# A change to a kernel

A Trainium2 kernel in raw Bass. Each change is traced through the code before it is run; then its result is given, and at the end why.

## The inputs

From the reference program:

~~~python
D_MODEL = 1024
BATCH = 1
SEQ = 256
DEPTH = 2
CTX_LEN = 256
GRID_W = 64
EPS = 1e-6
MLA_HEADS = 4
MLA_Q_RANK = 256
MLA_KV_RANK = 128
MLA_NOPE = 64
MLA_ROPE = 32
MLA_V = 64
ROPE_BASE = 10000.0
Q_BLOCK = 128
NA_HEADS = 4
NA_DIM = 64
NA_KR = 8
NA_KC = 16
ML_HEADS = 4
ML_QK = 64
ML_V = 128
ML_CHUNK = 128
N_EXPERTS = 16
D_EXPERT = 1024
EC_FACTOR = 2
MLA_W = MLA_HEADS * MLA_V
NA_W = NA_HEADS * NA_DIM
ML_W = ML_HEADS * ML_V
IN_SIZES = (MLA_Q_RANK, MLA_KV_RANK, MLA_ROPE,
            NA_W, NA_W, NA_W,
            ML_HEADS * ML_QK, ML_HEADS * ML_QK, ML_W, ML_W, 4 * ML_HEADS,
            3 * D_MODEL)
D_IN = sum(IN_SIZES)
kernel_name = 'hybrid_mla_natten_mlstm_ecmoe_diffusion'
_drawn_inputs = setup_inputs
def setup_inputs(seed: int = 0) -> dict:
    key = jax.random.key(seed)
    ks = iter(jax.random.split(key, 32))
    nrm = lambda shape, scale: jax.random.normal(next(ks), shape, jnp.float32) * scale
    L, D = DEPTH, D_MODEL
    f_bias = jnp.linspace(3.0, 6.0, ML_HEADS)
    gate_base = jnp.concatenate([jnp.zeros(ML_HEADS), f_bias, jnp.zeros(ML_HEADS), f_bias])
    return {
        'x': nrm((BATCH, SEQ, D), 1.0),
        'c': nrm((BATCH, D), 1.0),
        'ctx': nrm((BATCH, CTX_LEN, D), 1.0),
        'c_ctx': nrm((D,), 1.0),
        'w_mod': nrm((L, D, 6 * D), 0.5 * D ** -0.5),
        'b_mod': nrm((L, 6 * D), 0.02),
        'g_pre1': 1.0 + nrm((L, D), 0.02),
        'g_post1': 1.0 + nrm((L, D), 0.02),
        'g_pre2': 1.0 + nrm((L, D), 0.02),
        'g_post2': 1.0 + nrm((L, D), 0.02),
        'w_in': nrm((L, D, D_IN), D ** -0.5),
        'g_q': 1.0 + nrm((L, MLA_Q_RANK), 0.02),
        'g_kv': 1.0 + nrm((L, MLA_KV_RANK), 0.02),
        'w_uq': nrm((L, MLA_Q_RANK, MLA_HEADS, MLA_NOPE + MLA_ROPE), MLA_Q_RANK ** -0.5),
        'w_ukv': nrm((L, MLA_KV_RANK, MLA_HEADS, MLA_NOPE + MLA_V), MLA_KV_RANK ** -0.5),
        'rpb': nrm((L, NA_HEADS, 2 * NA_KR - 1, 2 * NA_KC - 1), 0.1),
        'b_ml_gates': gate_base + nrm((L, 4 * ML_HEADS), 0.1),
        'g_ml': 1.0 + nrm((L, ML_W), 0.02),
        'w_br_mla': nrm((L, MLA_W, D), MLA_W ** -0.5),
        'w_br_na': nrm((L, NA_W, D), NA_W ** -0.5),
        'w_br_ml': nrm((L, ML_W, D), ML_W ** -0.5),
        'w_out': nrm((L, D, D), D ** -0.5),
        'w_router': nrm((L, D, N_EXPERTS), D ** -0.5),
        'w_e1': nrm((L, N_EXPERTS, D, D_EXPERT), D ** -0.5),
        'w_e3': nrm((L, N_EXPERTS, D, D_EXPERT), D ** -0.5),
        'w_e2': nrm((L, N_EXPERTS, D_EXPERT, D), D_EXPERT ** -0.5),
    }
def setup_inputs(seed=0):
    import zlib
    import numpy as np
    out = dict(_drawn_inputs(seed))
    spreads = {}
    factors = {'g_post2': 3.091, 'g_q': 7.716, 'g_kv': 2.715, 'rpb': 5.281}
    for name, (base, spread) in spreads.items():
        noise = np.random.default_rng([zlib.crc32(name.encode()), seed]).standard_normal(out[name].shape)
        drawn = base * np.exp(spread * noise) if base else spread * noise
        out[name] = jnp.asarray(drawn.astype(out[name].dtype))
    for name, factor in factors.items():
        out[name] = (out[name] * factor).astype(out[name].dtype)
    return out
~~~

## The kernel

This version passes the check below. Parts that the changes do not touch are left out, as marked.

~~~python
from contextlib import ExitStack
import numpy as np
import concourse.bass as bass
from concourse import mybir
F32 = mybir.dt.float32
ALU = mybir.AluOpType
ACT = mybir.ActivationFunctionType
AX = mybir.AxisListType
P = 128
D = 1024
KD = D // P
CTX = 256
SEQ = 256
T = CTX + SEQ
EPS = 1e-6
NEG = -1e30
GRID_W = 64
HEADS = 4
# ... lines 19 to 21 left out
QK = NOPE + ROPE
NA_KR, NA_KC = 8, 16
RPB_R, RPB_C = 2 * NA_KR - 1, 2 * NA_KC - 1
# ... lines 25 to 29 left out
SLOT = 2048
BLK = SLOT // KD
C_CQ, C_CKV, C_NQ, C_NK, C_NV = 0, 256, 416, 672, 928
C_MQ, C_MK, C_MV, C_MO, C_MG, C_BG = 1184, 1440, 1696, 2208, 2720, 2736
MOD_GROUPS = [(l, g) for l in range(2) for g in range(3)]
# ... lines 35 to 49 left out
        self.tq = slice(self.t0, T)
# ... lines 51 to 73 left out
def before(name, l):
    return LAYER0[name] * l
SUMMED = [{2: 6, 3: 15}, {5: 6}]
# ... lines 77 to 88 stand in the diff
    loads += [("in", layer, c, BLK) for c in (C_CQ, C_MO, C_MO + BLK)]
    loads += [("in", layer, C_BG + m * D, BLK) for m in range(3)]
    loads += [("branch", layer, jp) for jp in range(2)]
    for jp in range(KD // 2):
        for m in range(3):
            if jp:
                loads += [("in", layer, C_BG + m * D + jp * BLK, BLK)]
            step = 3 * jp + m
            for u in (2 * step - 1, 2 * step):
                loads += [("mod", *MOD_GROUPS[o], k) for o, k in mods_summed(layer, u)]
        if 1 <= jp < KD // 2 - 1:
            loads += [("branch", layer, jp + 1)]
    loads += [("out", layer, nb) for nb in range(D // BLK)]
    return loads
def ring_loads(layer):
    return [w for w in weight_loads(layer) if w[0] != "branch"]
PROJECTIONS = ["gate_parts", "mq0", "gate_rows", "mq1", "mk0", "mk1", *(f"mv{h}{t}" for h in range(2) for t in range(4)),
# ... lines 106 to 116 stand in the diff
        else:
            b = turn % 4
            turn += 1
        same = [i for i, c in enumerate(PROJECTION_BANK) if c == b]
        BANK_USED_BY.append(same[-1] if same else None)
# ... lines 122 to 129 stand in the diff
for _e in range(N_EXP + 1):
    if _e < N_EXP:
        EXPERT_LOADS += [(_e, m, q) for m in range(2) for q in range(4)]
# ... lines 133 to 168 left out
    order = [(w, None) for w in weight_loads(l)]
# ... lines 170 to 172 left out
    ring = [e for e in experts if e[1] not in SPARE[l]]
# ... lines 174 to 181 left out
def backbone(nc, x, c, ctx, c_ctx, w_mod, b_mod, g_pre1, g_post1, g_pre2, g_post2, w_in, g_q, g_kv, w_uq, w_ukv,
             rpb, b_ml_gates, g_ml, w_br_mla, w_br_na, w_br_ml, w_out, w_router, w_e1, w_e3, w_e2, rope, out):
    with ExitStack() as stack:
# ... lines 185 to 187 left out
        def sem(name):
            if name not in sems:
                sems[name] = stack.enter_context(nc.semaphore(name))
            return sems[name]
        layers = [Layer(0), Layer(1)]
        X = sb("X", 4, D)
        ring = sb("ring", SLOTS, SLOT)
        held = sb("held", SLOT)
        rows = sb("rows", 7, 512)
        mod_tmp, b_row, g_row = (rows[:, i, :] for i in (4, 5, 6))
# ... lines 198 to 214 left out
        cT = sb("cT", KD, 32)
        modT = sb("modT", 2, 3, 4, 4, 2)
        bml = sb("bml", 2)
        one_add = sb("one_add", 3)
# ... lines 219 to 224 left out
        def view(at, *dims):
            n = int(np.prod(dims))
            assert at + n <= ARENA, (at, dims)
            v = arena[:, at:at + n]
            if len(dims) == 1:
                return v
            names = "abcde"[:len(dims)]
            return v.rearrange(f"p ({' '.join(names)}) -> p {' '.join(names)}",
                               **{k: d for k, d in zip(names, dims)})
# ... lines 234 to 239 stand in the diff
        aT = {"mla": view(6144, 2, T), "na": view(7168, 2, T)}
        mq = view(8192, 2, T)
        mk = view(9216, 2, T)
# ... lines 243 to 263 left out
        nq = view(18448, 2, T)
        nk = view(19472, 2, T)
        nv = view(20496, 4, HEADS * 64)
# ... lines 267 to 312 left out
        ps = stack.enter_context(nc.psum_tensor("ps", [P, 8, 512], F32))
        COL_C, COL_GQ, COL_GKV, COL_GML = 0, 16, 20, 22
        def mod_col(l, vec, k, s):
            return modT[:, l, vec // 2, k % 4, 2 * (vec % 2) + k // 4, s:s + 1]
        SH1, SC1, GT1, SH2, SC2, GT2 = range(6)
# ... lines 318 to 322 left out
        def w_slot(n):
            s = SLOT_OF[n]
            return spare_slots[s] if isinstance(s, str) else ring[:, s, :]
# ... lines 326 to 328 left out
        used = sem("weights_used")
# ... lines 330 to 332 left out
        def _(sp):
            for s, src in ((1, x), (0, ctx)):
                sp.dma_start(X[:, 2 * s:2 * s + 2, :], src.rearrange("a (c p) d -> p (a c) d", p=P)).then_inc(sem("x_loaded"), 16)
            sp.dma_start(vrow[0:8, :], c.rearrange("a (k p) -> (a k) p", p=P)).then_inc(small, 16)
            sp.dma_start(vrow[8:16, :], c_ctx.rearrange("(k p) -> k p", p=P)).then_inc(small, 16)
            sp.dma_start(vrow[16:20, :], g_q.rearrange("l (k p) -> (l k) p", p=P)).then_inc(small, 16)
            sp.dma_start(vrow[20:22, :], g_kv).then_inc(small, 16)
            sp.dma_start(vrow[22:30, :], g_ml.rearrange("l (k p) -> (l k) p", p=P)).then_inc(small, 16)
            sp.dma_start(rope_t[64:96, :, :], rope).then_inc(small, 16)
            def spare_free(l, name):
                if name[:3] == "mix" and name[3:].isdigit():
                    sp.wait_ge(sem("mg_branch"), before("mg_branch", l) + 24)
                    if l == 0:
                        sp.wait_ge(sem("mod_part"), 3 * KD + 4 + int(name[3:]) + 1)
                elif name == "held":
                    if l:
                        sp.wait_ge(used, expert_load(0, *EXPERT_LOADS[26]) + 1)
                    else:
                        sp.wait_ge(sem("mg_branch"), 24)
                elif name == "ctx_rows":
                    sp.wait_ge(sem("h1_tr"), 2 * 2)
                elif name == "mixer_consts":
                    sp.wait_ge(sem("roped"), before("roped", l) + 1)
                    sp.wait_ge(sem("proj_ready"), pj_index(l, "v3") + 1)
                elif name == "old_rows":
                    sp.wait_ge(sem("mod_tr"), 6)
                elif name == "ya0":
                    if l:
                        sp.wait_ge(sem("merged"), before("merged", l) + KD)
                    else:
                        sp.wait_ge(sem("x_post1"), 2)
                elif name in ("ya1", "gains"):
                    sp.wait_ge(sem("x_post1"), before("x_post1", l) + layers[l].nt)
                elif name == "yg":
                    sp.wait_ge(sem("n2_rstd"), before("n2_rstd", l) + layers[l].nt)
                    sp.wait_ge(sem("mod_summed"), 4)
                elif name == "xst1":
                    sp.wait_ge(sem("logit_parts"), before("logit_parts", l) + 2)
                else:
                    sp.wait_ge(sem("wo_ready"), before("wo_ready", l) + 4 * layers[l].nt)
            def load(n, dst, src):
                if isinstance(SLOT_OF[n], str):
                    spare_free(0 if n < BASE[1] else 1, SLOT_OF[n])
                elif PREVIOUS[n] is not None:
                    sp.wait_ge(used, PREVIOUS[n] + 1)
                sp.dma_start(dst, src).then_inc(landed(n), 16)
            for l in range(2):
                n_ring, n_expert = BASE[l], BASE[l] + len(ring_loads(l))
                for (kind, lw, *a), j in issue_order(l):
                    if kind == "mod4":
                        sp.wait_ge(sem("mg_branch"), 24)
                        if a[0] >= 4:
                            sp.wait_ge(sem("mod_part"), 3 * KD + a[0] - 3)
# ... lines 386 to 390 left out
                    if kind == "branch":
                        jp = a[0]
                        if jp < 2:
                            sp.wait_ge(sem("attn_score"), before("attn_score", l) + len(layers[l].units) // 2 + 1)
                        else:
                            sp.wait_ge(sem("mg_branch"), before("mg_branch", l) + 6 * (jp - 1))
                        cols = slice(jp * BLK, (jp + 1) * BLK)
# ... lines 398 to 402 left out
                    if kind == "max":
                        L, half = layers[l], a[0]
                        if half == 0:
                            sp.wait_ge(sem("rows_ready"), before("rows_ready", l) + 1)
                            for d in range(2):
                                dst = maxima[l].rearrange("(h d) t -> d h t", d=2)[d][:, L.tq]
                                sp.dma_start(dst, R3[32 * d:32 * d + HEADS, 2, L.tq]).then_inc(sem("maxima_stored"), 16)
                            sp.wait_ge(sem("maxima_stored"), 32 * (l + 1))
# ... lines 411 to 416 stand in the diff
                        load(n, w_slot(n)[:, 0:KD * a[1]].rearrange("p (k n) -> p k n", k=KD),
                             w_in[lw, :, a[0]:a[0] + a[1]].rearrange("(k p) n -> p k n", p=P))
                    elif kind == "out":
                        load(n, w_slot(n).rearrange("p (k n) -> p k n", k=KD),
                             w_out[lw, :, a[0] * BLK:(a[0] + 1) * BLK].rearrange("(k p) n -> p k n", p=P))
                    else:
                        e, m, q = a
                        load(n, w_slot(n), (w_e1, w_e3, w_e2)[m][l, e].rearrange("(q p k) n -> q p (k n)", q=4, p=P)[q])
                    if j is None:
                        n_ring += 1
            for s in range(2):
                sp.wait_ge(sem("x_post2"), before("x_post2", 1) + s + 1)
                sp.dma_start(out[0, s * P:(s + 1) * P, :], X[:, 2 + s, :]).then_inc(sem("out_stored"), 16)
            sp.wait_ge(sem("out_stored"), 32)
        @block.gpsimd
        def _(pool):
            done = [0]
            def own(ins):
                done[0] += 1
                ins.then_inc(sem("pool_own"), 1)
                pool.wait_ge(sem("pool_own"), done[0])
# ... lines 438 to 449 left out
            def mod_rows_load(o):
                l, g = MOD_GROUPS[o]
                if o:
                    pool.wait_ge(sem("mod_row"), o)
# ... lines 454 to 468 left out
            def mod_rows_wait():
                pool.wait_ge(sem("mod_rows_loaded"), rows_loaded[0])
                pool.nop().then_inc(sem("mod_rows_ready"), 1)
# ... lines 472 to 537 left out
            def rel_bias(l):
                pool.wait_ge(sem("sc_ready"), before("sc_ready", l) + HEADS)
                for r in range(2):
                    for h in range(HEADS):
                        at = ((l * HEADS + h) * RPB_R + NA_KR - 1 - 2 - r) * RPB_C + NA_KC - GRID_W
                        src = bass.AP(rpb.tensor, at, [[1, GRID_W], [RPB_C, 6], [1, GRID_W]])
# ... lines 544 to 572 left out
            def token_sums():
                pool.wait_ge(sem("n1_lat"), KD)
                pool.wait_ge(sem("n1_ctx"), KD)
                own(pool.tensor_tensor(S1, A21, A22, ALU.add))
                own(subtract(S2, S1, A11))
                pool.wait_ge(sem("proj_ready"), pj_index(0, "q3") + 1)
                own(subtract(S3, A11, A21))
                pool.wait_ge(sem("proj_ready"), pj_index(0, "gate5") + 1)
                own(subtract(S4, A12, S2))
                pool.nop().then_inc(sem("token_sums"), 1)
            def weight_sums(n):
                load = gate_block(n)
                B11, B12, B21, B22 = quarters(w_slot(load))
                pool.wait_ge(landed(load), 16 * USE[load])
                if n:
                    pool.wait_ge(sem("products"), 7 * (n - 1) + 1 + PRODUCTS.index("P5"))
                subtract(T1, B12, B11).then_inc(sem("weight_sums"), 1)
                pool.wait_ge(sem("weight_sums"), 4 * n + 1)
                if n:
                    pool.wait_ge(sem("products"), 7 * (n - 1) + 1 + PRODUCTS.index("P6"))
                subtract(T2, B22, T1).then_inc(sem("weight_sums"), 1)
                pool.wait_ge(sem("weight_sums"), 4 * n + 2)
                if n:
                    pool.wait_ge(sem("products"), 7 * (n - 1) + 1 + PRODUCTS.index("P4"))
# ... lines 597 to 605 left out
            def router_weights(l):
                pool.wait_ge(sem("mg_branch"), before("mg_branch", l) + 24)
                pool.wait_ge(sem("router_loaded"), 64 * (l + 1))
                pool.wait_ge(sem("mod_col"), 6 if l else 3)
                pool.wait_ge(sem("proj_ready"), pj_index(l, "q3") + 1)
# ... lines 611 to 618 left out
            for l, L in enumerate(layers):
# ... lines 620 to 627 left out
                for g in range(GROUPS):
# ... lines 629 to 638 left out
                    if g == 0:
                        pool.wait_ge(used, expert_load(l, 3, 0, 3) + 1 if l else expert_load(l, 2, 0, 3) + 1)
# ... lines 641 to 647 left out
        def _(pe):
            taken = [0]
            def next_slot():
                n = taken[0]
                taken[0] += 1
                pe.wait_ge(landed(n), 16 * USE[n])
                return w_slot(n)
            def transpose(o, i, n):
                return pe.transpose(o, i, ident[0:n, 0:n])
# ... lines 657 to 667 stand in the diff
                if mods:
                    o, k = mods[-1]
                    pe.wait_ge(sem("mod_part"), KD * (o - 1) + k + 1)
                taken[0] += len(mods)
                return len(mods)
            def mod_sum(o, acc):
                pe.wait_ge(sem("mod_part"), KD * o)
                pe.wait_ge(sem("mod_row"), o)
                streams = mod_streams(o)
                for s in streams:
                    for j in range(4):
                        mm = pe.matmul(ps[32 * j:32 * j + 32, 6, :], pick[:, s, :], acc[s][:, 512 * j:512 * j + 512],
                                       start=s == streams[0], stop=s == 1, skip_group_check=True)
                mm.then_inc(sem("mod_summed"), 1)
            def merge_mods(l, u):
                if l == 0 and u == 7:
                    mod_turn(1)
                for o, first in SUMMED[l].items():
                    if u == first + KD:
# ... lines 687 to 692 stand in the diff
                pe.wait_ge(sem("mod_row"), o + 1)
                if o:
                    pe.wait_ge(sem("mod_col"), o)
                for b in range(4):
                    cols = slice(128 * b, 128 * b + 128) if g == 0 else paired(b)
                    mm = transpose(ps[:, 7, 128 * b:128 * b + 128], src[:, cols], P)
                mm.then_inc(sem("mod_tr"), 1)
# ... lines 700 to 708 left out
            pj = [0]
# ... lines 710 to 716 left out
            def project(l, name, o, pairs, release=False):
# ... lines 718 to 722 left out
                for k, (a, b) in enumerate(pairs):
                    mm = pe.matmul(o(ps[:, PROJECTION_BANK[i], :]), a, b, start=k == 0, stop=k == len(pairs) - 1)
                    if k == 0 and slot_done[0]:
                        mm.then_inc(used, slot_done[0])
                        slot_done[0] = 0
                mm.then_inc(sem("proj_ready"), 1)
                slot_done[0] += release
            def blk(w, n=BLK):
                return w[:, 0:KD * n].rearrange("p (k n) -> p k n", k=KD)
            def feature_major(l, name, w, j, tok, release):
                project(l, name, lambda b: b[:, tok],
                        [(w[:, k, j * P:(j + 1) * P], hT[:, k, tok]) for k in range(KD)], release)
            def token_major(l, name, w, t, release):
                project(l, name, lambda b: b[:, 0:BLK],
                        [(hT[:, k, t * P:(t + 1) * P], w[:, k, :]) for k in range(KD)], release)
            for l, L in enumerate(layers):
                tq = L.tq
                if l == 0:
                    pe.wait_ge(sem("ident_ready"), 1)
# ... lines 742 to 753 stand in the diff
                        for k in range(KD):
                            mm = pe.matmul(ps[:, post_bank(t) + k // 4, k % 4 * P:(k % 4 + 1) * P], X[:, t, k * P:(k + 1) * P],
                                           diag[:, t, :], start=True, stop=True)
                            if k % 4 == 3:
                                mm.then_inc(sem("h1_tr"), 1)
# ... lines 759 to 773 stand in the diff
                    pj[0] += 1
                    if BANK_USED_BY[i] is not None:
                        pe.wait_ge(sem("proj_taken"), BANK_USED_BY[i] + 1)
                    for k in range(KD):
                        b = k % 4
# ... lines 779 to 799 stand in the diff
                for r in range(2):
                    for t in range(4):
                        mm = transpose(ps[:, 4, 256 * r + 64 * t:256 * r + 64 * t + 64],
                                       R3[0:64, r, t * P:(t + 1) * P], 64)
                mm.then_inc(sem("rows_tr"), 1)
                for half in range(2):
                    w = blk(next_slot())
# ... lines 807 to 812 left out
                pe.wait_ge(sem("proj_taken"), pj[0])
# ... lines 814 to 892 left out
                    .then_inc(sem("proj_ready"), 1)
# ... lines 894 to 926 left out
                def score(i):
                    kind, h, t = L.units[i]
# ... lines 929 to 937 left out
                def turn(i):
                    kind, h, t = L.units[i]
# ... lines 940 to 946 left out
                def values(i):
                    kind, h, t = L.units[i]
# ... lines 949 to 972 left out
                            mm.then_inc(sem("proj_ready"), 1)
# ... lines 974 to 981 left out
                            pe.wait_ge(sem("mod_row"), 2)
# ... lines 983 to 999 left out
                def branch_product(u, wb):
                    jp, m, half = u // 6, u // 2 % 3, u % 2
                    cols = slice(half * P, (half + 1) * P)
                    k0, src = ((0, aT["mla"]), (2, aT["na"]), (4, mT))[m]
# ... lines 1004 to 1103 left out
                        pe.wait_ge(sem("mod_col"), 6 if l else 4)
# ... lines 1105 to 1155 left out
                    pe.wait_ge(sem("mod_row"), 4)
                    for j in range(4):
                        mm = pe.matmul(ps[32 * j:32 * j + 32, 6, :], pick[:, 1, :], mod4_acc[j], start=True, stop=True)
                    mm.then_inc(sem("mod_summed"), 1)
# ... lines 1160 to 1180 left out
                            pe.wait_ge(sem("mod_row"), 5)
# ... lines 1182 to 1280 left out
                            pe.wait_ge(sem("mod_col"), 5)
# ... lines 1282 to 1306 left out
        def _(act):
            done = [0]
            def own(ins):
                done[0] += 1
                ins.then_inc(sem("act_own"), 1)
                act.wait_ge(sem("act_own"), done[0])
            def copy(o, i):
                return act.activation(o, i, ACT.Copy)
# ... lines 1315 to 1319 left out
            def mod_cols(o):
                l, g = MOD_GROUPS[o]
                act.wait_ge(sem("mod_tr"), o + 1)
                src = ps[:, 7, :].rearrange("p (b j r) -> p b j r", b=4, r=32)[:, :, :, 0:2]
                copy(modT[:, l, g, :, :, :], src).then_inc(sem("mod_col"), 1)
# ... lines 1325 to 1327 left out
            def h1_bank(t, b):
                act.wait_ge(sem("h1_tr"), 2 * t + b + 1)
                s_ = t // 2
                for i in range(4):
                    k = 4 * b + i
                    ins = act.activation(hT[:, k, t * P:(t + 1) * P], ps[:, post_bank(t) + b, i * P:(i + 1) * P], ACT.Identity,
                                         bias=mod_col(1, SH1, k, s_), scale=mod_col(1, SC1, k, s_))
                ins.then_inc(sem("h1_act"), 1)
            pj = [0]
            def bank(l, name):
                i = pj_index(l, name)
                assert i == pj[0]
                pj[0] += 1
                act.wait_ge(sem("proj_ready"), i + 1)
                return ps[:, PROJECTION_BANK[i], :]
            def took(ins):
                ins.then_inc(sem("proj_taken"), 1)
            def took_plain(o, i, func=ACT.Copy, scale=1.0):
                took(act.activation(o, i, func, scale=scale))
# ... lines 1347 to 1355 left out
            for l, L in enumerate(layers):
                tq, nt = L.tq, L.nt
                if l == 0:
                    act.wait_ge(sem("x_loaded"), 32)
                    for t in range(4):
                        norm_stat(1, t, junk1)
# ... lines 1362 to 1379 stand in the diff
                    took_plain(mq[:, 0, tq], bank(l, "mq0")[:, tq])
                act.wait_ge(sem("bml_loaded"), 128)
                b = bank(l, "gate_rows")
                for p0, row in ((0, rI), (64, rF)):
                    act.activation(row[p0:p0 + 32, :], b[p0:p0 + 32, :], ACT.Identity, bias=bml[p0:p0 + 32, l:l + 1])
                    ins = act.activation(row[p0 + 32:p0 + 64, :].rearrange("p (s t) -> p s t", s=2)[:, :, ::-1],
                                         b[p0 + 32:p0 + 64, :].rearrange("p (s t) -> p s t", s=2), ACT.Identity,
                                         bias=bml[p0 + 32:p0 + 64, l:l + 1])
                took(ins)
# ... lines 1389 to 1397 stand in the diff
                    .then_inc(sem("cols_ready"), 1)
                for half in range(2):
                    for t in range(4):
                        took_plain(mv1[:, t, 2 * half:2 * half + 2, 0:ML_V],
                                   bank(l, f"mv{half}{t}")[:, 0:256].rearrange("p (h v) -> p h v", h=2))
# ... lines 1403 to 1436 left out
                for j, (name, n_) in ((1, ("ckv_sum", P)), (0, ("cq_sum", Q_RANK))):
                    b = bank(l, name)
                    cols = tq if j == 0 else slice(0, T)
# ... lines 1440 to 1443 left out
                scale = float(np.float32(QK) ** np.float32(-0.5))
# ... lines 1445 to 1459 left out
                def pt_copy(i):
# ... lines 1461 to 1464 left out
                    copy(PT[i % 2][:, 0:n_], ps[:, 2 + i % 2, 0:n_]).then_inc(sem("attn_pt"), 1)
# ... lines 1466 to 1491 left out
                for u in range(24):
                    if l:
# ... lines 1494 to 1497 left out
                        src = early[u] if u < 6 else ps[:, u % 3, :]
                        dst = sg_m[u % 3]
                    elif u < 6:
                        if u >= 4:
                            act.wait_ge(sem("mg_used"), u - 2)
                        src, dst = early[u], sg_w[u % 4]
                    else:
# ... lines 1505 to 1508 left out
                        src = dst = sg_w[u % 4]
# ... lines 1510 to 1544 left out
                def parts_taken(js, n):
                    cols = slice(L.chunks[js[0]] * P, (L.chunks[js[-1]] + 1) * P)
# ... lines 1547 to 1587 left out
                for e in range(N_EXP + 1):
                    if e < N_EXP:
                        act.wait_ge(used, expert_load(l, e, 0, 3) + 1)
# ... lines 1591 to 1593 left out
                    if e:
                        act.wait_ge(sem("hid_tr"), before("hid_tr", l) + e)
                        copy(hidTs[l][:, 0:NW], ps[:, 2, 0:NW]).then_inc(sem("hidT_ready"), 1)
                    if e == N_EXP:
                        act.wait_ge(used, expert_load(l, N_EXP - 1, 2, 3) + 1)
# ... lines 1599 to 1640 left out
        def _(dve):
            done = [0]
            def own(ins):
# ... lines 1644 to 1656 stand in the diff
                                         op0=ALU.add, op1=ALU.mult).then_inc(sem("mod_row"), 1)
            def mod_part(o, k):
                lw = 1 if o == 5 else 0
                n = BASE[lw] + ring_loads(lw).index(("mod", *MOD_GROUPS[o], k))
# ... lines 1661 to 1665 left out
                if k == 0 and o > 1:
                    dve.wait_ge(sem("mod_summed"), o - 1)
# ... lines 1668 to 1674 left out
            def mod4_part(k):
# ... lines 1676 to 1679 left out
                for j in range(4):
                    cols = slice(512 * j, 512 * j + 512)
# ... lines 1682 to 1702 left out
            for l, L in enumerate(layers):
                tq, nt = L.tq, L.nt
                if l == 0:
                    for t in range(4):
                        norm_rows(t)
# ... lines 1708 to 1720 stand in the diff
                dve.wait_ge(sem("proj_taken"), pj_index(l, "gate_rows") + 1)
                fg = slice(64, 128)
                dve.scalar_tensor_tensor(out=rA[fg, :], in0=rF[fg, :], scalar=-1.0, in1=rF[fg, :],
# ... lines 1724 to 1748 left out
                def exponents(u):
# ... lines 1750 to 1755 left out
                    for s in range(4):
# ... lines 1757 to 1759 left out
                        dve.scalar_tensor_tensor(out=E[u % 2][:, s, t0 * P:t1 * P], in0=nm[:, t0 * P - L.t0:t1 * P - L.t0],
                                                 scalar=gcol[:, s, r:r + 1], in1=mask[:, m:m + (t1 - t0) * P],
                                                 op0=ALU.add, op1=ALU.min).then_inc(sem("e1_ready"), 1)
# ... lines 1763 to 1851 left out
                def row_max(i):
                    kind, h, t = L.units[i]
# ... lines 1854 to 1868 left out
                def head(i):
                    kind, h, t = L.units[i]
# ... lines 1871 to 1957 left out
                def post1(j, t):
# ... lines 1959 to 1961 left out
                    for nb in range(4):
                        o = 4 * j + nb
                        cols = slice(nb * BLK, (nb + 1) * BLK)
# ... lines 1965 to 2016 left out
                    dve.wait_ge(sem("mod_summed"), 4)
# ... lines 2018 to 2054 left out
                def scatter_add(g):
                    for o in range(NB_):
# ... lines 2057 to 2059 left out
                        dve.tensor_tensor(y, y, ps[:, 4 + o % 4, :], ALU.add).then_inc(sem("ya_added"), 1)
                gathered_lat(0)
                for e in range(N_EXP + 1):
# ... lines 2063 to 2069 left out
                    if e < N_EXP:
                        dve.wait_ge(sem("silu"), before("silu", l) + e + 1)
                        dve.wait_ge(used, expert_load(l, e, 1, 3) + 1)
                        dve.tensor_tensor(hids[l][:, 0:NW], sghs[l][:, 0:NW], ps[:, 1, 0:NW], ALU.mult)\
                            .then_inc(sem("hid_ready"), 1)
                    if e:
                        ee = (e - 1) % GROUP
                        dve.wait_ge(used, expert_load(l, e - 1, 2, 3) + 1)
# ... lines 2078 to 2089 left out
                def residual(j):
                    t = L.chunks[j]
                    dve.wait_ge(sem("post2_rstd"), before("post2_rstd", l) + j + 1)
                    dve.scalar_tensor_tensor(out=X[:, t, :], in0=Ya[:, t, :], scalar=stat[:, 40 + t:41 + t], in1=X[:, t, :],
                                             op0=ALU.mult, op1=ALU.add).then_inc(sem("x_post2"), 1)
# ... lines 2095 to 2097 left out
                if l == 0:
# ... lines 2099 to 2105 left out
                    h1_bank(0, 0)
                    h1_bank(0, 1)
                    h1_bank(1, 0)
# ... lines 2109 to 2116 stand in the diff
    return (4, 6, 0, 2)[t]
def turned_bank(L, j):
    return ((2, 6) if L.nt == 2 else (4, 6, 0, 4))[j]
# ... lines 2120 to 2122 left out
    si, c2, half = o // 4, (o // 2) % 2, o % 2
# ... lines 2124 to 2127 left out
    order = [(b, si) for b in range(2) for si in range(L.ns)] if g == 0 else [(b, si) for si in reversed(range(L.ns)) for b in range(2)]
# ... lines 2129 to 2154 left out
def kernel(**inputs):
# ... lines 2156 to 2161 left out
    for name in _INS:
        a = _np.ascontiguousarray(inputs[name])
        arrays[f"in_{name}_dram"] = a
        args.append(nc.dram_tensor(f"in_{name}_dram", a.shape, _mybir.dt.from_np(a.dtype), kind="ExternalInput").ap())
    a = rope_table()
    arrays["rope_dram"] = a
    args.append(nc.dram_tensor("rope_dram", a.shape, _mybir.dt.from_np(a.dtype), kind="ExternalInput").ap())
    args.append(nc.dram_tensor("out_0_dram", (1, SEQ, D), _mybir.dt.from_np(_np.dtype("float32")), kind="ExternalOutput").ap())
# ... lines 2170 to 2172 left out
~~~

## The check

Each version is built for the chip and then run in the instruction-level simulator with its race detector on. The run must end, and the outputs must be finite and agree with the reference within bounds. A version can fail by a data race, a semaphore race, a deadlock, NaN or inf, wrong values, a read of memory that it has not written, or a refusal by the build. The simulator fills memory that was never written with NaN and refuses most reads of bytes that still belong to an earlier tile.

## Change 1, to the kernel above

~~~diff
--- before.py
+++ after.py
@@ -77,12 +77,16 @@
 FIRST_SUMMED = [(0, 1), (2,), (3,), (4, 5), (6, 7), (), ()]
 def mods_summed(l, u):
     return [(o, u - first) for o, first in SUMMED[l].items() if first <= u < first + KD]
+HALVES = ((0, 1, 4, 5), (2, 3, 6, 7))
+FIRST_FEATURES = HALVES[0] + HALVES[1]
+FIRST_DONE = ("first_", "")
 def weight_loads(layer):
-    loads = [("mod", *MOD_GROUPS[0], k) for k in range(KD)] if layer == 0 else []
+    loads = [("modcols", q, j) for q in range(2) for j in range(4)] if layer == 0 else []
     for c, ks in zip((C_MQ, C_MK, C_MV, C_MV + BLK, C_NQ, C_NK, C_NV), FIRST_SUMMED):
         if c in (C_NQ, C_NV):
             loads.append(("max", layer, int(c == C_NV)))
-        loads.append(("in", layer, c, BLK))
+        if layer or c not in (C_MQ, C_MK):
+            loads.append(("in", layer, c, BLK))
         if layer == 0:
             loads += [("mod", *MOD_GROUPS[1], k) for k in ks]
     loads += [("in", layer, C_CKV, C_NQ - C_CKV)]
@@ -106,11 +110,14 @@
       "nq0", "nq1", "nk0", "nk1", *(f"nv{t}" for t in range(4)), "ckv", "kr_parts", "cq0", "cq1", "kr", "ckv_sum", "cq_sum",
       "mo0", "mo1", *(f"q{h}" for h in range(HEADS)), "k0", "k1", *(f"v{t}" for t in range(4)), "mo2", "mo3",
       *(f"gate{f}" for f in range(6))]
+FIRST_PROJECTIONS = ["mq0", "mq1", "mk0", "mk1", "gate_parts", "gate_rows"]
 PROJECTION_BANK, BANK_USED_BY = [], []
 def _assign_banks():
     turn = 0
-    for name in 2 * PROJECTIONS:
-        if name[:2] in ("nq", "nk", "nv"):
+    for i, name in enumerate(FIRST_PROJECTIONS + (2 * PROJECTIONS)[len(FIRST_PROJECTIONS):]):
+        if i < len(FIRST_PROJECTIONS):
+            b = (0, 1, 2, 3, 4, 7)[i]
+        elif name[:2] in ("nq", "nk", "nv"):
             b = 7
         elif name[:4] == "gate" and name[4] != "_":
             b = 6 + int(name[4]) % 2
@@ -122,8 +129,8 @@
         PROJECTION_BANK.append(b)
 _assign_banks()
 def pj_index(l, name):
-    if l == 0 and name in ("gate_parts", "mq0"):
-        return int(name == "gate_parts")
+    if l == 0 and name in FIRST_PROJECTIONS:
+        return FIRST_PROJECTIONS.index(name)
     return l * len(PROJECTIONS) + PROJECTIONS.index(name)
 GROUPS = N_EXP // GROUP
 EXPERT_LOADS = []
@@ -234,6 +241,7 @@
         hT = view(0, KD, T)
         mT = view(4096, HEADS, T)
         gate_sum = view(21008, 2, 2, 32)
+        first_mq = view(16400, SLOT)
         first_acc = [view(4096, SLOT), view(6144, SLOT)]
         kr_parts = view(15888, T)
         gate_parts = view(22032, T)
@@ -411,6 +419,15 @@
                         nt_ = T - L.t0
                         load(n, w_slot(n)[:, 0:4 * nt_].rearrange("p (u t) -> p u t", u=4),
                              maxima[l, 4 * half:4 * half + 4, L.tq].rearrange("(a u) t -> a u t", a=1).to_broadcast([P, 4, nt_]))
+                    elif kind == "modcols":
+                        q, j = lw, a[0]
+                        if q == 1 and j == 0:
+                            for w, col in ((first_mq, C_MQ), (held, C_MK)):
+                                sp.dma_start(w[:, :].rearrange("p (k n) -> p k n", k=KD),
+                                             w_in[0, :, col:col + BLK].rearrange("(k p) n -> p k n", p=P)).then_inc(sem(f"first_landed_{col}"), 16)
+                        at = MOD_GROUPS[0][1] * SLOT + 512 * j + 256 * q
+                        load(n, w_slot(n).rearrange("p (k n) -> p k n", k=KD),
+                             w_mod[0, :, at:at + 256].rearrange("(k p) n -> p k n", p=P))
                     elif kind == "mod":
                         load(n, w_slot(n), w_mod[lw, a[1] * P:(a[1] + 1) * P, a[0] * SLOT:(a[0] + 1) * SLOT])
                     elif kind == "in":
@@ -657,11 +674,11 @@
             def keep_busy(n, cols):
                 for _ in range(n):
                     pe.matmul(ps[:, 1, 0:cols], ident[:, :], X[:, 3, 0:cols], start=True, stop=True)
-            def mod_product(o, k):
-                w = next_slot()
-                for j in range(4):
-                    mm = pe.matmul(ps[32 * j:32 * j + 32, 6, :], cT[:, k, :], w[:, 512 * j:512 * j + 512],
-                                   start=k == 0, stop=k == KD - 1, skip_group_check=True)
+            def first_mod(q, j):
+                w = next_slot().rearrange("p (k n) -> p k n", k=KD)
+                for k in range(KD):
+                    mm = pe.matmul(ps[32 * j:32 * j + 32, 5 + q, 0:256], cT[:, k, :], w[:, k, :], start=k == 0, stop=k == KD - 1,
+                                   skip_group_check=True)
                 mm.then_inc(used, 1)
             def mods_done(l, u):
                 mods = mods_summed(l, u - 2) + mods_summed(l, u - 1)
@@ -687,6 +704,14 @@
                         mod_sum(o, mod_acc)
                     if u == first + KD + 2:
                         mod_turn(o)
+            def first_mod_turn(q):
+                pe.wait_ge(sem(FIRST_DONE[q] + "mod_row"), 1)
+                if q:
+                    pe.wait_ge(sem("first_mod_col"), 1)
+                for i in range(2):
+                    b = 2 * q + i
+                    mm = transpose(ps[:, 7, 128 * i:128 * i + 128], mod_tmp[:, 128 * b:128 * b + 128], P)
+                mm.then_inc(sem(FIRST_DONE[q] + "mod_tr"), 1)
             def mod_turn(o):
                 l, g = MOD_GROUPS[o]
                 src = mod_tmp[:, :] if g == 0 else gate_row(l, g)
@@ -742,12 +767,10 @@
                     pe.wait_ge(sem("vrow_ready"), 1)
                     transpose(ps[:, 7, 0:30], vrow[0:30, :], 30).then_inc(sem("vrow_tr"), 1)
                     pe.wait_ge(sem("vcol_ready"), 1)
-                    for k in range(KD // 2):
-                        mod_product(0, k)
+                    for j in range(4):
+                        first_mod(0, j)
                     first_turn()
-                    for k in range(KD // 2, KD):
-                        mod_product(0, k)
-                    mod_turn(0)
+                    first_mod_turn(0)
                 else:
                     for t in range(4):
                         pe.wait_ge(sem("diag_ready"), t + 1)
@@ -759,15 +782,29 @@
                     pe.wait_ge(sem("h1_act"), 3)
                     pe.wait_ge(sem("h1_dve"), 5)
                 pe.wait_ge(sem("wgp_ready"), before("wgp_ready", l) + 1)
-                def first_rows_mq0(w):
-                    assert pj[0] == pj_index(0, "mq0")
-                    pj[0] += 1
-                    for k in range(KD):
-                        pe.wait_ge(sem("n1_lat"), k + 1)
-                        pe.wait_ge(sem("n1_ctx"), k + 1)
-                        mm = pe.matmul(ps[:, PROJECTION_BANK[pj_index(0, "mq0")], :], w[:, k, 0:P], hT[:, k, :],
-                                       start=k == 0, stop=k == KD - 1)
-                    mm.then_inc(sem("proj_ready"), 1)
+                def first_rows(k, names):
+                    for name in names:
+                        w, col = (first_mq, C_MQ) if name[:2] == "mq" else (held, C_MK)
+                        pe.wait_ge(sem(f"first_landed_{col}"), 16)
+                        j = int(name[2])
+                        mm = pe.matmul(ps[:, PROJECTION_BANK[pj_index(0, name)], :], w[:, :].rearrange("p (k n) -> p k n", k=KD)[:, k, j * P:(j + 1) * P],
+                                       hT[:, k, :], start=k == FIRST_FEATURES[0], stop=k == FIRST_FEATURES[-1], skip_group_check=True)
+                        if k == FIRST_FEATURES[-1]:
+                            assert pj[0] == pj_index(0, name)
+                            pj[0] += 1
+                            mm.then_inc(sem("proj_ready"), 1)
+                def first_projections():
+                    names = FIRST_PROJECTIONS[:4]
+                    for i, k in enumerate(FIRST_FEATURES):
+                        pe.wait_ge(sem("n1_lat"), i + 1)
+                        pe.wait_ge(sem("n1_ctx"), i + 1)
+                        first_rows(k, names[:2])
+                        if i == 3:
+                            first_mod_turn(1)
+                        first_rows(k, names[2:])
+                        if i in (0, 1, 2):
+                            for j in ((0,), (1, 2), (3,))[i]:
+                                first_mod(1, j)
                 def parts_of(name, stationary):
                     i = pj_index(l, name)
                     assert i == pj[0]
@@ -779,21 +816,22 @@
                         mm = pe.matmul(ps[32 * b:32 * b + 32, PROJECTION_BANK[i], :], stationary(k), hT[:, k, :],
                                        start=k < 4, stop=k >= 4, skip_group_check=True)
                     mm.then_inc(sem("proj_ready"), 1)
-                w = blk(next_slot())
                 if l == 0:
-                    first_rows_mq0(w)
+                    first_projections()
                     parts_of("gate_parts", lambda k: mgw[:, k, :])
                 else:
+                    w = blk(next_slot())
                     parts_of("gate_parts", lambda k: mgw[:, k, :])
                     feature_major(l, "mq0", w, 0, tq, False)
                 pe.wait_ge(sem("proj_taken"), pj_index(l, "gate_parts") + 1)
                 project(l, "gate_rows", lambda b: b[:, :], [(gate_sum.rearrange("p f d h -> p (f d h)"), gate_parts)])
-                feature_major(l, "mq1", w, 1, tq, True)
                 if l == 0:
                     first_mods(0)
-                w = blk(next_slot())
-                for j in range(2):
-                    feature_major(l, f"mk{j}", w, j, slice(0, T), j == 1)
+                else:
+                    feature_major(l, "mq1", w, 1, tq, True)
+                    w = blk(next_slot())
+                    for j in range(2):
+                        feature_major(l, f"mk{j}", w, j, slice(0, T), j == 1)
                 if l == 0:
                     first_mods(1)
                 pe.wait_ge(sem("rows_ready"), before("rows_ready", l) + 1)
@@ -1362,18 +1400,24 @@
                     for k in range(KD):
                         act.wait_ge(sem("n1_tr"), k + 1)
                         copy(hT[:, k, 0:CTX], ps[:, k % 2, 0:CTX]).then_inc(sem("raw_ctx"), 1)
-                    mod_cols(0)
-                    act.wait_ge(sem("mod_col"), 1)
                     act.wait_ge(sem("raw_ctx"), KD)
-                    for k in range(KD):
-                        v = hT[:, k, 0:CTX]
-                        act.activation(v, v, ACT.Identity, bias=mod_col(0, SH1, k, 0), scale=mod_col(0, SC1, k, 0))\
-                            .then_inc(sem("n1_ctx"), 1)
+                    for q in range(2):
+                        act.wait_ge(sem(FIRST_DONE[q] + "mod_tr"), 1)
+                        src = ps[:, 7, 0:256].rearrange("p (b j r) -> p b j r", b=2, r=32)[:, :, :, 0:2]
+                        copy(modT[:, 0, 0, 2 * q:2 * q + 2, :, :], src).then_inc(sem(FIRST_DONE[q] + "mod_col"), 1)
+                        act.wait_ge(sem(FIRST_DONE[q] + "mod_col"), 1)
+                        for k in HALVES[q]:
+                            v = hT[:, k, 0:CTX]
+                            act.activation(v, v, ACT.Identity, bias=mod_col(0, SH1, k, 0), scale=mod_col(0, SC1, k, 0))\
+                                .then_inc(sem("n1_ctx"), 1)
                 else:
                     for t in range(1, 4):
                         h1_bank(t, 1)
                 if l == 0:
-                    took_plain(mq[:, 0, tq], bank(l, "mq0")[:, tq])
+                    for c2 in range(2):
+                        took_plain(mq[:, c2, tq], bank(l, f"mq{c2}")[:, tq])
+                    for c2 in range(2):
+                        took_plain(mk[:, c2, :], bank(l, f"mk{c2}"), scale=0.125)
                     took_plain(gate_parts, bank(l, "gate_parts"))
                 else:
                     took_plain(gate_parts, bank(l, "gate_parts"))
@@ -1389,9 +1433,10 @@
                 act.wait_ge(sem("abs_f"), before("abs_f", l) + 1)
                 own(act.activation(rA[64:128, :], rA[64:128, :], ACT.Exp, scale=-1.0))
                 act.activation(rA[64:128, :], rA[64:128, :], ACT.Ln, bias=1.0).then_inc(sem("log1p"), 1)
-                took_plain(mq[:, 1, tq], bank(l, "mq1")[:, tq])
-                for c2 in range(2):
-                    took_plain(mk[:, c2, :], bank(l, f"mk{c2}"), scale=0.125)
+                if l:
+                    took_plain(mq[:, 1, tq], bank(l, "mq1")[:, tq])
+                    for c2 in range(2):
+                        took_plain(mk[:, c2, :], bank(l, f"mk{c2}"), scale=0.125)
                 act.wait_ge(sem("rows_tr"), before("rows_tr", l) + 1)
                 copy(gcol, ps[:, 4, 0:256].rearrange("p (t r) -> p t r", t=4))
                 act.activation(enm, ps[:, 4, 256:512].rearrange("p (t r) -> p t r", t=4), ACT.Exp, scale=-1.0)\
@@ -1644,13 +1689,17 @@
                 done[0] += 1
                 ins.then_inc(sem("dve_own"), 1)
                 dve.wait_ge(sem("dve_own"), done[0])
+            def first_mod_row(q):
+                cols = slice(256 * q, 256 * q + 256)
+                dve.wait_ge(used, 4 * q + 4)
+                dve.wait_ge(sem("mod_rows_ready"), 1)
+                own(dve.tensor_tensor(mod_tmp[:, cols], ps[:, 5 + q, 0:256], b_row[:, cols], ALU.add))
+                dve.scalar_tensor_tensor(out=mod_tmp[:, cols], in0=mod_tmp[:, cols], scalar=one_add[:, 0:1], in1=g_row[:, cols],
+                                         op0=ALU.add, op1=ALU.mult).then_inc(sem(FIRST_DONE[q] + "mod_row"), 1)
             def mod_row(o):
                 l, g = MOD_GROUPS[o]
                 dst = mod_tmp[:, :] if g == 0 else gate_row(l, g)
-                if o:
-                    dve.wait_ge(sem("mod_summed"), o)
-                else:
-                    dve.wait_ge(used, mod_loaded(o))
+                dve.wait_ge(sem("mod_summed"), o)
                 dve.wait_ge(sem("mod_rows_ready"), o + 1)
                 own(dve.tensor_tensor(dst, ps[:, 6, :], b_row[:, :], ALU.add))
                 dve.scalar_tensor_tensor(out=dst, in0=dst, scalar=one_add[:, g:g + 1], in1=g_row[:, :],
@@ -1708,13 +1757,14 @@
                     for k in range(KD):
                         dve.wait_ge(sem("n1_tr"), k + 1)
                         dve.tensor_copy(hT[:, k, CTX:T], ps[:, 2 + k % 2, 0:SEQ]).then_inc(sem("raw_lat"), 1)
-                    mod_row(0)
-                    dve.wait_ge(sem("mod_col"), 1)
                     dve.wait_ge(sem("raw_lat"), KD)
-                    for k in range(KD):
-                        v = hT[:, k, CTX:T]
-                        dve.tensor_scalar(v, v, mod_col(0, SC1, k, 1), mod_col(0, SH1, k, 1), ALU.mult, ALU.add)\
-                            .then_inc(sem("n1_lat"), 1)
+                    for q in range(2):
+                        first_mod_row(q)
+                        dve.wait_ge(sem(FIRST_DONE[q] + "mod_col"), 1)
+                        for k in HALVES[q]:
+                            v = hT[:, k, CTX:T]
+                            dve.tensor_scalar(v, v, mod_col(0, SC1, k, 1), mod_col(0, SH1, k, 1), ALU.mult, ALU.add)\
+                                .then_inc(sem("n1_lat"), 1)
                 if l == 0:
                     for k in FIRST_SUMMED[0]:
                         mod_part(1, k)
@@ -2109,8 +2159,6 @@
                     diagonal(3)
                     h1_bank(2, 0)
                     h1_bank(3, 0)
-def mod_loaded(o):
-    return ring_loads(0).index(("mod", *MOD_GROUPS[o], KD - 1)) + 1
 def mod_streams(o):
     return (1,) if o == 5 else (0, 1)
 def post_bank(t):
~~~

### Trace

1. Hunks in order.
- Load list: eight `("modcols", q, j)` replace the eight group-0 `mod` loads; layer 0 loses the ring loads C_MQ and C_MK.
- Bank table: the first six layer-0 projections get banks 0, 1, 2, 3, 4, 7; `pj_index` follows.
- `first_mq = view(16400, SLOT)`.
- SP: `modcols` loads, plus DMAs into `first_mq` and `held` on `first_landed_1184` and `first_landed_1440`.
- PE: `first_mod` (banks 5, 6), `first_mod_turn` (bank 7), `first_projections`; mq1 and mk move before gate_parts.
- ACT: two halves of modT and hT ctx; the takes are reordered.
- DVE: `first_mod_row(q)`; two halves of hT lat. `mod_loaded` goes.

2. Load layout. Piece (q, j) covers columns `512 * j + 256 * q`, 256 wide, as `p k n`: 8 × 256 = 2048, exactly one slot. `first_mod` contracts `cT[:, k, :]` with `w[:, k, :]`; row k·128+p matches the old `a[1] * P` rows. Its output is `ps[32j:32j+32, 5+q, 0:256]`. Each j sits in its own quadrant and finishes all eight k before the next j, so no `start` clears another j's bits; the Trainium skill's PSUM page puts the zero region at bank × quadrant. Correct.

3. Does a half hold the right features? `mod_col` reads `modT[l, g, k % 4, 2*(vec%2)+k//4, s]`, so the b axis is k % 4. Half q transposes b = 2q and 2q+1 from `mod_tmp[:, 128b:128b+128]` and the copy targets `modT[:, 0, 0, 2*q:2*q+2]`. q=0 gives k % 4 in {0, 1}, which is k = 0, 1, 4, 5; q=1 gives 2, 3, 6, 7. `HALVES` matches. Source and destination shapes are both [128, 2, 4, 2]. `b_row` and `g_row` use the same columns 256q..256q+255.

4. Semaphore names. `FIRST_DONE = ("first_", "")`: half 0 raises `first_mod_row`, `first_mod_tr`, `first_mod_col` once; half 1 raises `mod_row`, `mod_tr`, `mod_col` once. The unprefixed counts after group 0 are 1 as before, so `mod_turn(o)` with `mod_row >= o+1`, `mod_cols` with `mod_tr >= o+1`, `mod_sum` with `mod_row >= o` and the SP wait `mod_tr >= 6` keep their meaning. Having "mod_row" mean both halves is right, since DVE issues half 1 after half 0 has already gone through `mod_col`.

5. `used`. `first_mod` increments once on its last k. After q=0 the count is 4, after q=1 it is 8; DVE waits `4 * q + 4`. Only `first_mod` contributes up to then, because PE reaches the first `first_mods` after all eight. Slot order: modcols 0..7, then mods (0,1) at 8, 9, mod 2 at 10, then C_MV. PE takes eight slots, `first_mods(0)` two, `first_mods(1)` one, then mv. No `next_slot()` runs for mq or mk in layer 0, because `w = blk(next_slot())` moved to the else branch and the mk one with it. Consistent.

6. PE loop and deadlock. i=0 (k=0): waits n1_lat 1 and n1_ctx 1, multiplies four projections, then `first_mod(1, 0)`. i=1: `first_mod(1, 1)` and `(1, 2)`. i=2: `first_mod(1, 3)`, so `used` reaches 8. i=3 (k=5): n1 counts 4, mq pair, then `first_mod_turn(1)` waits `mod_row >= 1`. DVE finishes its four lat features, passes `used >= 8`, and raises it. ACT finishes its four ctx features, then copies on `mod_tr`. i=4 (k=2) needs count 5, which half 1 supplies. i=7 (k=7) needs 8. No cycle inside this chain. Both engines walk `HALVES[q]` in `FIRST_FEATURES` order, so count i+1 means that feature.

7. Could the earlier wait `wgp_ready` close a cycle? PE passes it before `first_mod(1, ...)`, so `mod_row` 1 now comes after it, where formerly `mod_turn(0)` came first. If Pool issued `mod_rows_load(1)`, which waits `mod_row >= 1`, before producing `wgp_ready`, there would be a hang. The Pool call order and the `wgp_ready` producer are left out; open, with nothing printed that shows the bad order.

8. Accumulation. mq0, mq1, mk0, mk1 accumulate in separate banks 0..3, interleaved over k; start at k=0 and stop at k=7, first and last of `FIRST_FEATURES`. The groups never share a bank. Banks 0..3 carried the raw transposes: ACT reads `k % 2`, DVE `2 + k % 2`. ACT passes `raw_ctx >= KD` and DVE `raw_lat >= KD` before any n1 increment, and PE waits on n1. Closed.

9. Bank 7. The vrow transpose there is consumed before `vcol_ready`. Half 1's transpose waits `first_mod_col >= 1`, so ACT's read is complete. gate_rows in bank 7 has `BANK_USED_BY` None, yet PE waits `proj_taken >= pj_index(gate_parts)+1 = 5`, which ACT reaches after its half-1 copy. nq0 then finds gate_rows (index 5) as previous user. Bank 4: gate_parts is taken before `rows_tr` writes it. Bank 5 is read by DVE while PE writes bank 6; `mod_sum`, which writes bank 6 later, waits `mod_row >= o`. No collision.

10. Take order. PE asserts: mq0, mq1 (0, 1), mk0, mk1 (2, 3), gate_parts 4, gate_rows 5. ACT: mq0, mq1, mk0, mk1, gate_parts, gate_rows, and the later `if l:` block skips layer 0. `bank` asserts hold. mv00 is index 6 in both tables. The rotation after it starts at turn 0 instead of 6, and `BANK_USED_BY` is recomputed from `PROJECTION_BANK`. Layer 1's first projection still follows `h1_act >= 3` and `h1_dve >= 5`, which cover all eight half-tiles. DVE's `proj_taken >= 6` for gate_rows equals ACT's sixth take.

11. Deferred releases. With mk gone after `first_mods(0)`, three mod slots may be released only at a later project, past the `rows_ready` wait. `rows_ready` needs no load beyond mod 2 at index 10 among the printed dependencies, so a later release does not by itself block it. The body of `first_mods` is left out.

12. `held`. Its layer-0 expert load waits `mg_branch >= 24`, far behind mk. The DMA into it is unguarded and is its first printed access; PE waits `first_landed_1440 >= 16`, a full count of one DMA on its own semaphore.

13. `first_mq`, columns 16400..18447. kr_parts ends at 16400 and nq begins at 18448; mq, mk, first_acc, gate_sum and gate_parts lie outside. Does another view use it early? The definitions between are left out, as are `junk1` and S1/S2, which Pool writes once n1 is done. A later DVE mixer write would follow `proj_taken` 6, hence all mq matmuls. Nothing printed overlaps during its life.

14. Same-engine hazards. The second op in `first_mod_row` reads `mod_tmp` written under `own`, which waits. DVE and ACT wait for `mod_col` before reading modT, raw_ctx and raw_lat before in-place updates. Half 1's modT and mod_tmp writes are byte-disjoint from half 0's readers.

15. Weighing. Every printed count, bank and index closes. The riskiest new access is the unguarded DMA into `first_mq` with its PE reads, ordered by `pe.wait_ge(sem(f"first_landed_{col}"), 16)`. The remaining doubts are unseen: Pool's order around `wgp_ready`, and other tenants of 16400 or `held`. The forecast is a pass.

Verdict before the run: it passes the check (chance of passing: 77 in 100).

### Result

The version failed with a data race.

~~~text
RaceCondition: Single-core race (core 0)
WRITE(ring) without proper synchronization with prior op WRITE(ring) that updates weights_landed_0 to 16, but this WRITE only waited on weights_landed_0 >= 0. Both are SDMA packets (numbered per (queue, engine) ring, over the whole run, in the order their producers registered them): prior is packets on HWDGE queue of SP (qSPDynamicHW) engines 0,1,2,3,4,5,6,7,8,9,10,11,12,13,14,15 (#8 on engine 0); current is packets on HWDGE queue of SP (qSPDynamicHW) engines 0,1,2,3,4,5,6,7,8,9,10,11,12,13,14,15 (#9 on engine 0): same ring (engine 0), but no packet from #8 up to (not including) #9 carries DMB [cut]
Prior Instruction I-60 :  SP DMACopy out=[dt.float32@ring_set:[[14336, 128], [256, 8], [1, 256]]] in=[dt.float32@in_w_mod_dram_set:[[6144, 128], [786432, 8], [1, 256]]] queue=qSPDynamicHW mode=Copy oob_is_err=True cce_op=AluOpType.bypass single_packet=False ant_dge_precooked=True  update:S[weights_landed_0]+=16
Current Instruction I-61 :  SP DMACopy out=[dt.float32@ring_set:[[14336, 128], [256, 8], [1, 256]]] in=[dt.float32@in_w_mod_dram_set+512:[[6144, 128], [786432, 8], [1, 256]]] queue=qSPDynamicHW mode=Copy oob_is_err=True cce_op=AluOpType.bypass single_packet=False ant_dge_precooked=True  update:S[weights_landed_0]+=16
~~~

## Trying a fix

Prior I-60 reads `w_mod` at offset 0, piece (0, 0); current I-61 reads it at +512, piece (0, 1). Both write `ring` without an offset and raise `weights_landed_0`, so both took slot 0. I-61 waited only for `weights_landed_0 >= 0`; the message is cut after "DMB". The SP loop unpacks `j` from `issue_order(l)`, None for a ring load, and closes with `if j is None:` and `n_ring += 1`. The added `q, j = lw, a[0]` overwrites it with 0 to 3, so no `modcols` load advances `n_ring`; the left-out choice of `n` likely reads `n_ring`. A repair can keep the loop's `j` intact. Renaming the local piece index does this at the source. Among the printed SP branches no other rebinds `j`.

~~~diff
--- before.py
+++ after.py
@@ -421,10 +421,10 @@
                              maxima[l, 4 * half:4 * half + 4, L.tq].rearrange("(a u) t -> a u t", a=1).to_broadcast([P, 4, nt_]))
                     elif kind == "modcols":
-                        q, j = lw, a[0]
-                        if q == 1 and j == 0:
+                        q, piece = lw, a[0]
+                        if q == 1 and piece == 0:
                             for w, col in ((first_mq, C_MQ), (held, C_MK)):
                                 sp.dma_start(w[:, :].rearrange("p (k n) -> p k n", k=KD),
                                              w_in[0, :, col:col + BLK].rearrange("(k p) n -> p k n", p=P)).then_inc(sem(f"first_landed_{col}"), 16)
-                        at = MOD_GROUPS[0][1] * SLOT + 512 * j + 256 * q
+                        at = MOD_GROUPS[0][1] * SLOT + 512 * piece + 256 * q
                         load(n, w_slot(n).rearrange("p (k n) -> p k n", k=KD),
                              w_mod[0, :, at:at + 256].rearrange("(k p) n -> p k n", p=P))
~~~

With `j` left at None, eight `modcols` loads advance `n_ring` by eight, matching PE's eight `next_slot()` calls and the later load indices. The ring has seven slots, so load 7 reuses slot 0 after `used` reaches 1, which `first_mod(0, 0)` supplies. The rename adds no wait and no space. The first fault stopped the run early, so a hidden one may remain: Pool's order around `wgp_ready`, or another tenant of `first_mq` or `held`. A pass is likelier. Chance of passing: 77 in 100.

The patched version passed the check.

The run confirms the rename: each `modcols` load advances `n_ring`, and no second fault showed on the Pool order, `first_mq` or `held`. The patched version was not run on a chip. It cures the fault, adds no wait and gives up nothing of the change. "so load 7 reuses slot 0" is a guess: the row step 14336 fits seven slots, but the lines that fill `SLOT_OF` are left out. No other printed place needs mending.

## Why change 1 failed

The deciding rule is Python name binding, read from the code: a name assigned in a branch of a loop body replaces the loop's own variable until the next trip, so the tail of the body reads the new value. Before the change the `mod` branch indexed `a[0]` and `a[1]` directly and bound no name that the tail reads.

A chip would be harmed (not run). The Trainium skill's DMA page says two DMAs through one engine are not ordered. Even landed in order, the pieces share one slot while PE takes successive loads.

The trace in hindsight. Step 5 went wrong: "Slot order: modcols 0..7, then mods (0,1) at 8, 9". That order was taken from the load list and from PE's count. The SP side that must issue those indices was never run. Step 2 checked the address and layout of "Piece (q, j)" without asking what else in that loop is called `j`.

The printed code was enough to see the counter stall, though the lines that set `n` from it are left out. Two trips by hand leave `n_ring` at its starting value both times.

Step 6 found no cycle in the chain, but only by relying on that slot order. In the failing version, load 1's slot is likely filled by none of the eight modcols DMAs. Step 11's "mod 2 at index 10" rests on the same order and does not hold on the SP side there. Step 15's "Every printed count, bank and index closes" falls with it, and its "riskiest new access", the DMA into `first_mq`, was not the one that raced. The doubts it left open, Pool's order and other tenants of 16400 or `held`, brought no failure in the patched version. Step 9's "Bank 5 is read by DVE while PE writes bank 6" is wrong about the timing: PE starts `first_mod(1, 0)` only after `first_mod_turn(0)` has waited for `first_mod_row`, which DVE raises after its read of bank 5. Its conclusion of no collision is unaffected. Steps 3, 4 and 8 stand, as they concern the layout, the semaphore names and the matmul groups alone.

To carry over. When a new branch is added inside a long issue loop, compare every name it assigns with the loop's own variables and with what the tail of the loop still reads. Then run the load counter for two trips on the issuing queue as well as on the consumer.
